# A change to a kernel

A Trainium2 kernel in raw Bass. Each change is traced through the code before it is run; then its result is given, and at the end why.

## The inputs

From the reference program:

~~~python
D_MODEL = 1024
BATCH = 1
SEQ = 128
DEPTH = 2
DEC_BATCH = 1
DEC_SEQ = 256
PAST_LEN = 128
GRID_W = 64
HA = 4
DHA = 64
A_W = HA * 2 * DHA
POOL_WINDOWS = (2, 4, 8, 16)
POOL_G = 4
POOL_GC = 128
POOL_W = POOL_G * POOL_GC
HC = 8
KVC = 2
REPC = HC // KVC
DHC = 64
WINDOW = 128
C_W = HC * DHC
N_BRANCH = 3
BRANCH_W = 512
QBLK = 128
SPLITS = (A_W, A_W, A_W, POOL_W, C_W, KVC * DHC, KVC * DHC)
IN_W = sum(SPLITS)
ROPE_BASE = 10000.0
ROT_HALF = 32
D_FF = 2816
N_EXP = 8
TOP_K = 2
D_FF_E = 1408
N_DENSE = (DEPTH + 1) // 2
N_MOE = DEPTH // 2
EPS = 1e-6
NEG_INF = -1e30
kernel_name = "hybrid_diffusion_prefix_step"
F32 = jnp.float32
_drawn_inputs = setup_inputs
def setup_inputs(seed: int = 0) -> dict:
    key = jax.random.key(seed)
    ks = iter(jax.random.split(key, 40))
    def nrm(shape, scale=1.0):
        return jax.random.normal(next(ks), shape, F32) * scale
    def gain(shape):
        return 1.0 + nrm(shape, 0.05)
    D = D_MODEL
    return {
        "x_prompt": nrm((BATCH, SEQ, D)),
        "x_sample": nrm((DEC_BATCH, DEC_SEQ, D)),
        "cache_diff_k": nrm((DEC_BATCH, DEPTH, PAST_LEN, HA, 2, DHA)),
        "cache_diff_v": nrm((DEC_BATCH, DEPTH, PAST_LEN, HA, 2 * DHA)),
        "cache_win_k": nrm((DEC_BATCH, DEPTH, PAST_LEN, KVC, DHC)),
        "cache_win_v": nrm((DEC_BATCH, DEPTH, PAST_LEN, KVC, DHC)),
        "c": nrm((DEC_BATCH, D)),
        "c_ctx": nrm((D,)),
        "w_ada": nrm((DEPTH, D, 6 * D), 0.5 * D ** -0.5),
        "b_ada": nrm((DEPTH, 6 * D), 0.01),
        "norm1_g": gain((DEPTH, D)),
        "norm2_g": gain((DEPTH, D)),
        "w_in": nrm((DEPTH, D, IN_W), D ** -0.5),
        "w_gate": nrm((DEPTH, D, N_BRANCH * D), D ** -0.5),
        "lam_p": nrm((DEPTH, 4, DHA), 0.1),
        "subln_g": gain((DEPTH, 2 * DHA)),
        "w_pool": nrm((DEPTH, POOL_G, POOL_GC, POOL_GC), POOL_GC ** -0.5),
        "pool_scale": gain((DEPTH, POOL_W)),
        "sink": nrm((DEPTH, HC), 0.5),
        "w_branch": nrm((DEPTH, N_BRANCH, BRANCH_W, D), BRANCH_W ** -0.5),
        "w_out": nrm((DEPTH, D, D), D ** -0.5),
        "w_ff_gate": nrm((N_DENSE, D, D_FF), D ** -0.5),
        "w_ff_up": nrm((N_DENSE, D, D_FF), D ** -0.5),
        "w_ff_down": nrm((N_DENSE, D_FF, D), D_FF ** -0.5),
        "w_router": nrm((N_MOE, D, N_EXP), D ** -0.5),
        "w_ex_gate": nrm((N_MOE, N_EXP, D, D_FF_E), D ** -0.5),
        "w_ex_up": nrm((N_MOE, N_EXP, D, D_FF_E), D ** -0.5),
        "w_ex_down": nrm((N_MOE, N_EXP, D_FF_E, D), D_FF_E ** -0.5),
        "final_g": gain((D,)),
    }
def setup_inputs(seed=0):
    import zlib
    import numpy as np
    out = dict(_drawn_inputs(seed))
    spreads = {}
    factors = {'cache_win_k': 3.122,
     'cache_win_v': 3.073,
     'b_ada': 2.898,
     'subln_g': 4.454,
     'pool_scale': 4.079,
     'sink': 22.681,
     'norm2_g': 2.674}
    for name, (base, spread) in spreads.items():
        noise = np.random.default_rng([zlib.crc32(name.encode()), seed]).standard_normal(out[name].shape)
        drawn = base * np.exp(spread * noise) if base else spread * noise
        out[name] = __import__('jax').numpy.asarray(drawn.astype(out[name].dtype))
    for name, factor in factors.items():
        out[name] = (out[name] * factor).astype(out[name].dtype)
    return out
~~~

## The kernel

This version passes the check below. Parts that the changes do not touch are left out, as marked.

~~~python
import math
from contextlib import ExitStack
import numpy as np
import concourse.bass as bass
from concourse import mybir
F32 = mybir.dt.float32
F32R = mybir.dt.float32r
ALU = mybir.AluOpType
ACT = mybir.ActivationFunctionType
X = mybir.AxisListType.X
P = 128
D = 1024
KD = D // P
DEPTH = 2
BLK = 3
T = BLK * P
# ... lines 17 to 23 left out
IN_W = 3 * A_COLS + 512 + HC * DHC + 2 * KVC * DHC
D_FF = 2816
F_U = 1408
# ... lines 27 to 32 stand in the diff
ORDER = (1, 0, 2)
N_MIX = N_WIN + 3 * 6 + 4
GU = KF
DOWN = ((0, 1), (2, 3), (4, 5), (6, 7), (8,), (9,), (10,))
UNIT = GU + len(DOWN)
assert N_MIX % RING == 0 and UNIT % RING == 0
BASE = (0, N_MIX + N_HALF * UNIT)
# ... lines 40 to 43 left out
N_ADA = 6 * D // P
ADA_RING = 2
R_BADA, R_N1, R_N2, R_PS, R_SUB, R_C, R_CTX, R_FIN, R_END = 0, 48, 56, 64, 68, 69, 77, 85, 93
SH1, SC1, G1, SH2, SC2, G2 = (8 * i for i in range(6))
def shape_constants():
    ident = np.eye(P, dtype=np.float32)
# ... lines 50 to 69 left out
    rope = np.zeros((P, 2, 2, 32), np.float32)
    for b in range(2):
        a = ang[b * P:(b + 1) * P].reshape(P, 32)
# ... lines 73 to 82 stand in the diff
    with ctx:
        top = [(nc.sbuf_base + 31) // 32 * 32]
        sb_end = nc.sbuf_base + nc.sbuf_bytes_remaining
        def at(name, cols, offset, dt=F32, shape=None):
            return nc.alloc_sbuf_tensor_at(name, [P] + list(shape or [cols]), dt, offset=offset)
        def place(name, shape, dt=F32):
            n = int(np.prod(shape)) * 4
            t = nc.alloc_sbuf_tensor_at(name, [P] + list(shape), dt, offset=top[0])
            top[0] += (n + 31) // 32 * 32
            return t
        def sem(name):
            return ctx.enter_context(nc.semaphore(name))
# ... lines 95 to 100 stand in the diff
        hlo = place("hlo", [KD, T], F32R)
        scratch_at = top[0]
        macc = place("macc", [KD, T])
        gbuf_at = top[0]
# ... lines 105 to 111 stand in the diff
        ones = place("ones", [P])
        epsc = place("epsc", [1])
        wpool = place("wpool", [4, P])
# ... lines 115 to 117 left out
        mods = place("mods", [DEPTH, N_ADA, 2])
# ... lines 119 to 121 left out
        nsink = place("nsink", [DEPTH, HC])
        lamp = place("lamp", [DEPTH, 2])
        neglam = place("neglam", [DEPTH])
# ... lines 125 to 130 stand in the diff
        qTA = place("qTA", [4, T])
        kTA = place("kTA", [4, 512])
        qTC = place("qTC", [4, T])
# ... lines 134 to 146 left out
        xtok = at("xtok", BLK * D, scratch_at, shape=[BLK, D])
        poolm = at("poolm", POOL_COLS, scratch_at, shape=[4, T + 2 * P])
        hidhi = at("hidhi", KF * T, shared, F32R, [KF, T])
# ... lines 150 to 156 stand in the diff
        assert top[0] <= sb_end, (top[0], sb_end)
        assert shared + 2 * KF * T * 4 + 6144 <= sb_end
        ident = cst[:, 0:P]
# ... lines 160 to 162 left out
        ps = ctx.enter_context(nc.psum_tensor("ps", [P, 8, 512], F32))
        def pair(g):
            return ps[:, 2 * g:2 * g + 2, 0:T]
        raw_in = [sem(f"raw_in{j}") for j in range(RING)]
        hi_done, lo_done, mm_done = sem("hi_done"), sem("lo_done"), sem("mm_done")
# ... lines 168 to 172 left out
        sq_done, ssq_done, xn_done, hf_done = sem("sq_done"), sem("ssq_done"), sem("xn_done"), sem("hf_done")
# ... lines 174 to 176 left out
        poolm_in, kv_out = sem("poolm_in"), sem("kv_out")
        pool_mm, pool_ev, pooly_mm = sem("pool_mm"), sem("pool_ev"), sem("pooly_mm")
        s_done, nmax_done, e_done, p_done = sem("s_done"), sem("nmax_done"), sem("e_done"), sem("p_done")
        tp_done, pt_evac, pv_done, o_evac = sem("tp_done"), sem("pt_evac"), sem("pv_done"), sem("o_evac")
        osq_done, oss_done, on_done = sem("osq_done"), sem("oss_done"), sem("on_done")
# ... lines 182 to 188 stand in the diff
        rms_done, orms_done = sem("rms_done"), sem("orms_done")
        lam_done, lam_sums, chain_p = sem("lam_done"), sem("lam_sums"), sem("chain_p")
        rt_sub, rt_exp, wrout_in = sem("rt_sub"), sem("rt_exp"), sem("wrout_in")
# ... lines 192 to 210 left out
        def _(sp):
            def halves(n, dst, src, axis_cols=None):
                if n >= RING:
                    sp.wait_ge(lo_done, n - RING + 1)
                for i in range(2):
                    sp.dma_start(dst[i], src[i]).then_inc(raw_in[n % RING], 16)
            def k_by_cols(n, w, k, c0, width):
                d = raw[:, n % RING, 0:k * width].rearrange("p (k c) -> p k c", k=k)
                s = w.rearrange("(k p) c -> p k c", p=P)[:, :, c0:c0 + width]
# ... lines 220 to 225 stand in the diff
                    n = l * N_ADA + j
                    if n >= ADA_RING:
                        sp.wait_ge(ada_used, n - ADA_RING + 1)
                    sp.dma_start(ada[:, n % ADA_RING], w[:, :, j * P:(j + 1) * P]).then_inc(ada_in[n % ADA_RING], 16)
            sp.dma_start(cst[:, :], const[:, 0:C_POOL]).then_inc(init_in, 16)
# ... lines 231 to 245 left out
            for l in range(DEPTH):
                for s in range(N_WIN):
                    k_by_cols(BASE[l] + s, a["w_in"][l], KD, 256 * s, 256)
                for o, br in enumerate(ORDER):
                    for half in range(2):
                        for j in range(2):
                            k_by_cols(gate_slot(l, o, half, j), a["w_gate"][l], KD,
                                      br * D + 512 * half + 256 * j, 256)
# ... lines 254 to 287 stand in the diff
            pool.memset(ones[:, :], 1.0).then_inc(ones_set, 1)
            def layer_loads(l):
                if l == 0:
                    pool.wait_ge(v_ev, 2)
                    pool.wait_ge(lam_done, DEPTH)
# ... lines 293 to 304 left out
                pool.dma_start(poolm[:, :, :].rearrange("p g c -> p (g c)"), const[:, C_POOL:C_POOL + POOL_COLS]).then_inc(poolm_in, 16)
            layer_loads(0)
# ... lines 307 to 312 stand in the diff
                pe.matmul(out, s[0], m[0], start=first, stop=False, **kw)
                pe.matmul(out, s[0], m[1], start=False, stop=False, **kw)
                return pe.matmul(out, s[1], m[0], start=False, stop=last, **kw)
# ... lines 316 to 470 left out
            def out_projection(l):
                pe.wait_ge(merged_ready, l + 1)
                pe.wait_ge(gate_evac, 12 * (l + 1))
                for j in range(4):
                    n = out_slot(l, j)
                    pe.wait_ge(lo_done, n + 1)
                    if j >= 2:
# ... lines 478 to 502 stand in the diff
                    for s in range(GU):
                        pe.wait_ge(lo_done, u * UNIT + (n0 + s + 1))
                        if s == 1:
                            pe.wait_ge(unit_done, u + u0)
# ... lines 507 to 543 left out
            for l in range(DEPTH):
# ... lines 545 to 549 left out
                branch(l, 1)
                attention(l, 1)
# ... lines 552 to 560 stand in the diff
                for k in range(KD):
                    mm = pe.transpose(ps[:, 2 * b + k // 4, (k % 4) * P:(k % 4 + 1) * P],
# ... lines 563 to 565 left out
        def _(act):
            copy = ACT.Copy
# ... lines 568 to 576 left out
            def modulate(i):
# ... lines 578 to 580 left out
                for k in range(KD):
                    for v, t in ((0, slice(P, T)), (1, slice(0, P))):
                        act.activation(macc[:, k, t], macc[:, k, t], ACT.Identity,
# ... lines 584 to 589 stand in the diff
                g = s % 2
                src = ps[:, 2 * g:2 * g + 2, :].rearrange("p a c -> p (a c)")[:, 0:BLK * 256].rearrange(
# ... lines 592 to 700 left out
            def units(l):
                n0 = BASE[l] + N_MIX
                h0 = 0 if l == 0 else N_HALF * GU
                with act.Fori(0, N_HALF if l == 0 else N_EXP) as u:
                    def unit_hi(s):
                        act.wait_ge(raw_in[s % RING], u * (32 * UNIT // RING) + 32 * ((n0 + s) // RING + 1))
                        act.wait_ge(mm_done, u * UNIT + (n0 + s - RING + 1))
                        used = len(DOWN[s - GU]) * D if GU <= s < UNIT else SLOT
                        act.activation(whi[:, s % RING, 0:used], raw[:, s % RING, 0:used], copy).then_inc(hi_done, 1)
                    for s in range(UNIT):
                        unit_hi(s + 2)
                        if s < GU:
                            act.wait_ge(mm_done, u * UNIT + (n0 + s + 1))
# ... lines 714 to 719 stand in the diff
            act.activation(cols[:, :, :], ps[:, 4, 0:256].rearrange("p (l c) -> p l c", l=2)[:, :, 0:R_END],
                           copy).then_inc(v_ev, 1)
            act.wait_ge(v_ev, 1)
            act.activation(silc[:, :, :], cols[:, 0, R_C:R_FIN].rearrange("p (v k) -> p v k", v=2),
                           ACT.Silu).then_inc(silc_ready, 1)
# ... lines 725 to 729 left out
            for l in range(DEPTH):
# ... lines 731 to 755 left out
                act.wait_ge(merge_done, 6 * (l + 1))
                act.activation(hhi[:, :, :], macc[:, :, :], copy).then_inc(mh_done, 1)
                for j in range(4):
                    hi(out_slot(l, j + 2))
# ... lines 760 to 772 stand in the diff
                act.activation(macc[:, k, :], macc[:, k, :], copy, scale=cols[:, 0, R_FIN + k:R_FIN + k + 1]
                               ).then_inc(chain_m, 1)
            for b in range(BLK):
# ... lines 776 to 779 left out
                dst = y_prompt[0] if b == 0 else y_sample[0, (b - 1) * P:b * P]
# ... lines 781 to 784 left out
        def _(dve):
            count = [0]
            def link(ins):
                count[0] += 1
                ins.then_inc(chain_v, 1)
                dve.wait_ge(chain_v, count[0])
            def lo(n):
                dve.wait_ge(hi_done, n + 1)
                dve.tensor_tensor(wlo[:, n % RING, :], raw[:, n % RING, :], whi[:, n % RING, :].bitcast(F32),
                                  ALU.subtract).then_inc(lo_done, 1)
            def normalise(i):
                dve.wait_ge(rms_done, i + 1)
# ... lines 797 to 803 stand in the diff
            def modulations(l):
                dve.wait_ge(ada_read, 1 + l * N_ADA // 2)
# ... lines 806 to 892 left out
            def residual(l, n, j):
                dve.wait_ge(mm_done, n + 1)
                for c in range(2):
                    m = 2 * j + c
                    for v, t in ((0, slice(P, T)), (1, slice(0, P))):
                        x = dve.scalar_tensor_tensor(xT[:, m, t], ps[:, 2 * (n % 2) + c, t], mods[:, l, G1 + m, v:v + 1],
# ... lines 899 to 927 stand in the diff
                per = 2 + (l == 1)
                c0 = 0 if l == 0 else N_HALF * GU * 2
                with dve.Fori(0, N_HALF if l == 0 else N_EXP) as u:
                    def unit_lo(s):
                        used = len(DOWN[s - GU]) * D if GU <= s < UNIT else SLOT
                        dve.wait_ge(hi_done, u * UNIT + (n0 + s + 1))
                        dve.tensor_tensor(wlo[:, s % RING, 0:used], raw[:, s % RING, 0:used],
                                          whi[:, s % RING, 0:used].bitcast(F32), ALU.subtract).then_inc(lo_done, 1)
                    def hop(ins, s, i):
                        ins.then_inc(chain_u, 1)
                        dve.wait_ge(chain_u, u * (GU * per) + (c0 + s * per + i))
                    for s in range(UNIT):
                        unit_lo(s + 2)
                        if s < GU:
                            dve.wait_ge(sil_done, u * GU + (h0 + s + 1))
                            hop(dve.tensor_tensor(val[:, s % 2, :], sil[:, s % 2, :], ps[:, 2 * (s % 2) + 1, 0:T], ALU.mult), s, 1)
                            if l == 1:
                                hop(dve.tensor_tensor(val[:, s % 2, :], val[:, s % 2, :], gbc[:, bass.ds(u, 1), :].rearrange("p a t -> p (a t)"), ALU.mult), s, 2)
                            hop(dve.tensor_copy(hidhi[:, s, :], val[:, s % 2, :]), s, per)
                            dve.tensor_tensor(hidlo[:, s, :], val[:, s % 2, :], hidhi[:, s, :].bitcast(F32),
                                              ALU.subtract).then_inc(hid_done, 1)
                    dve.wait_ge(mm_done, u * UNIT + (n0 + UNIT))
                    for m in range(KD):
                        for v, t, src in ((0, slice(P, T), ps[:, 2 + m // 2, (m % 2) * 256:(m % 2 + 1) * 256]),
                                          (1, slice(0, P), ps[:, 6 + m // 4, (m % 4) * P:(m % 4 + 1) * P])):
                            x = dve.scalar_tensor_tensor(xT[:, m, t], src, mods[:, l, G2 + m, v:v + 1], xT[:, m, t],
                                                         ALU.mult, ALU.add)
                    x.then_inc(unit_done, 1)
# ... lines 956 to 967 left out
            for l in range(DEPTH):
# ... lines 969 to 988 left out
                dve.tensor_tensor(hlo[:, :, :], macc[:, :, :], hhi[:, :, :].bitcast(F32), ALU.subtract).then_inc(merged_ready, 1)
                for j in range(4):
                    lo(out_slot(l, j + 2))
                    residual(l, out_slot(l, j), j)
# ... lines 993 to 1001 stand in the diff
        "sink", "w_branch", "w_out", "w_ff_gate", "w_ff_up", "w_ff_down", "w_router", "w_ex_gate", "w_ex_up",
        "w_ex_down", "final_g"]
# ... lines 1004 to 1014 left out
    const = shape_constants()
# ... lines 1016 to 1021 left out
~~~

## The check

Each version is built for the chip and then run in the instruction-level simulator with its race detector on. The run must end, and the outputs must be finite and agree with the reference within bounds. A version can fail by a data race, a semaphore race, a deadlock, NaN or inf, wrong values, a read of memory that it has not written, or a refusal by the build. The simulator fills memory that was never written with NaN and refuses most reads of bytes that still belong to an earlier tile. The race detector takes semaphore waits and drains, with what follows from them, as order. Queue order serves between TensorE's matmuls and transposes, except in the row-tile case below; on another engine it does not order a compute instruction's write after an earlier compute instruction's read, whatever the distance. It also counts as data races, when nothing orders them, two engines on one PSUM bank and 32-partition quadrant, reads included; two matmuls from different row tiles of one tiling mode into one bank and quadrant; and two Pool instructions in which different Q7 cores both read or both write the same 16 partitions, the cores being counted from each operand's start partition. A wait on an engine's compute instruction covers its earlier compute instructions. Most reads of SBUF or PSUM bytes last written under another tensor's name are refused, padding included.

## Change 1, to the kernel above

~~~diff
--- before.py
+++ after.py
@@ -27,6 +27,9 @@
 KF = F_U // P
 N_EXP = 8
 N_HALF = D_FF // F_U
+CAP = 160
+MAX_ROUNDS = -(-T // CAP)
+CW = KD * CAP
 RING = 3
 SLOT = 16 * P
 N_WIN = IN_W // 256
@@ -73,10 +76,15 @@
         rope[:, b, 0], rope[:, b, 1] = np.cos(a), np.sin(a)
     tri = np.zeros((P, 8, 8), np.float32)
     tri[:] = (np.arange(8)[None, :] < np.arange(8)[:, None])
+    before = (q[:, None] < q[None, :]).astype(np.float32)
+    slots = np.broadcast_to(np.arange(CAP, dtype=np.float32), (P, CAP))
+    slot_of_row = np.stack([q, q + P], 1).astype(np.float32)
     return np.concatenate([ident, mask.reshape(P, 256), rope.reshape(P, 128), tri.reshape(P, 64),
-                           pool.reshape(P, -1)], 1).astype(np.float32)
+                           pool.reshape(P, -1), before, slots, slot_of_row], 1).astype(np.float32)
 C_MASK, C_ROPE, C_TRI, C_POOL = 128, 384, 512, 576
 POOL_COLS = 4 * (T + 2 * P)
+C_SLOT = C_POOL + POOL_COLS
+SLOT_COLS = P + CAP + 2
 def prefix_step_kernel(nc, a, outs, const):
     y_prompt, y_sample, new_dk, new_dv, new_wk, new_wv = outs
     ctx = ExitStack()
@@ -95,6 +103,7 @@
         raw = place("raw", [RING, SLOT])
         whi = place("whi", [RING, SLOT], F32R)
         wlo = place("wlo", [RING, SLOT], F32R)
+        ada_at = top[0]
         ada = place("ada", [ADA_RING, KD, P])
         xT = place("xT", [KD, T])
         hhi = place("hhi", [KD, T], F32R)
@@ -105,7 +114,9 @@
         gbuf = place("gbuf", [4, T])
         oraw_at = top[0]
         oraw = place("oraw", [4, T])
+        ohi_at = top[0]
         ohi = place("ohi", [4, T], F32R)
+        olo_at = top[0]
         olo = place("olo", [4, T], F32R)
         rstd = place("rstd", [T])
         cst = place("cst", [C_POOL])
@@ -125,6 +136,11 @@
         small = place("small", [2, 10])
         rsm = place("rsm", [BLK, 16])
         gates = place("gates", [BLK, N_EXP])
+        posx = place("posx", [BLK, N_EXP + 1])
+        gwx = place("gwx", [BLK, N_EXP + 1])
+        gws = place("gws", [2, 2])
+        rounds = nc.alloc_sbuf_tensor_at("rounds", [P, 1], mybir.dt.int32, offset=top[0])
+        top[0] += 32
         shared = top[0]
         vtok = place("vtok", [BLK, 640])
         utok = place("utok", [BLK, 512])
@@ -150,7 +166,21 @@
         hidlo = at("hidlo", KF * T, shared + KF * T * 4, F32R, [KF, T])
         sil = at("sil", 2 * T, shared + 2 * KF * T * 4, shape=[2, T])
         val = at("val", 2 * T, shared + 2 * KF * T * 4 + 3072, shape=[2, T])
-        gbc = at("gbc", N_EXP * T, scratch_at, shape=[N_EXP, T])
+        prow = at("prow", N_EXP * T, scratch_at, shape=[N_EXP, T])
+        gat = at("gat", BLK * CAP + 96, ohi_at, F32R)
+        sct = at("sct", 2 * T, ohi_at + 2304, F32R, [2, T])
+        xgh = at("xgh", CW, olo_at, F32R)
+        ysb = at("ysb", CW + 96, oraw_at)
+        yhi = at("yhi", 2 * D, ada_at, F32R, [2, D])
+        ehh = at("ehh", KF * CAP, shared, F32R, [KF, CAP])
+        ehl = at("ehl", KF * CAP, shared + 4 * KF * CAP, F32R, [KF, CAP])
+        xgl = at("xgl", CW, shared + 8 * KF * CAP, F32R)
+        ylo = at("ylo", 2 * D, shared + 8 * KF * CAP + 4 * CW, F32R, [2, D])
+        esil = at("esil", 2 * CAP, gbuf_at + 1536, shape=[2, CAP])
+        evalu = at("evalu", 2 * CAP, gbuf_at + 1536 + 8 * CAP, shape=[2, CAP])
+        slotc = at("slotc", SLOT_COLS, gbuf_at + 1536 + 16 * CAP)
+        assert 1536 + 16 * CAP + 4 * SLOT_COLS <= 4 * 4 * T and 2304 + 8 * T <= 4 * 4 * T
+        htok = [x[:, :, :].rearrange("p k t -> p (k t)").rearrange("p (b d) -> p b d", b=BLK) for x in (hhi, hlo)]
         yout = at("yout", BLK * D, shared, shape=[BLK, D])
         rcmp = at("rcmp", 2 * BLK * 64, gbuf_at, shape=[2, BLK, 64])
         rope_t = at("rope_t", 256, oraw_at, shape=[2, 128])
@@ -182,7 +212,14 @@
         oh_done, o_ready = sem("oh_done"), sem("o_ready")
         gate_evac, merge_done = sem("gate_evac"), sem("merge_done")
         mh_done, merged_ready, out_evac = sem("mh_done"), sem("merged_ready"), sem("out_evac")
-        rt_done, gates_ready, gb_done, gbc_ready = sem("rt_done"), sem("gates_ready"), sem("gb_done"), sem("gbc_ready")
+        rt_done, gates_ready, sel_ready = sem("rt_done"), sem("gates_ready"), sem("sel_ready")
+        h2_tr, h2_hi, h2_lo, slotc_in, pos_mm = sem("h2_tr"), sem("h2_hi"), sem("h2_lo"), sem("slotc_in"), sem("pos_mm")
+        pos_ready, prow_mm, prow_ready, exp_init = sem("pos_ready"), sem("prow_mm"), sem("prow_ready"), sem("exp_init")
+        gat_ready, gather_done, xgh_done, xg_ready = sem("gat_ready"), sem("gather_done"), sem("xgh_done"), sem("xg_ready")
+        esil_done, ehid_done, ysb_done, gws_moved = sem("esil_done"), sem("ehid_done"), sem("ysb_done"), sem("gws_moved")
+        yt_done, yh_done, yl_done = sem("yt_done"), sem("yh_done"), sem("yl_done")
+        sc_done, sc_evac, sct_ready, round_done = sem("sc_done"), sem("sc_evac"), sem("sct_ready"), sem("round_done")
+        chain_e = sem("chain_e")
         sil_done, hid_done, unit_done = sem("sil_done"), sem("hid_done"), sem("unit_done")
         y_tr, y_ev, y_out = sem("y_tr"), sem("y_ev"), sem("y_out")
         chain_v, chain_u, chain_m = sem("chain_v"), sem("chain_u"), sem("chain_m")
@@ -220,6 +257,19 @@
                 halves(n, [d[:, 0:k // 2], d[:, k // 2:k]], [s[:, 0:k // 2], s[:, k // 2:k]])
                 if n - 2 in GATES:
                     modulation(1, PER_GATE * GATES.index(n - 2), PER_GATE)
+            def unit_slot(w, s):
+                j = s % RING
+                if s < GU:
+                    d = raw[:, j, :].rearrange("p (w k c) -> p w k c", w=2, k=KD)
+                    pieces = [(d[:, i], w[i][:, :, s * P:(s + 1) * P]) for i in range(2)]
+                else:
+                    f = DOWN[s - GU]
+                    d = raw[:, j, 0:len(f) * D].rearrange("p (k c) -> p k c", c=D)
+                    h = D // 2
+                    pieces = [(d[:, :, i * h:(i + 1) * h], w[2][:, f[0]:f[-1] + 1, i * h:(i + 1) * h])
+                              for i in range(2)]
+                for dst, src in pieces:
+                    sp.dma_start(dst, src).then_inc(raw_in[j], 16)
             def modulation(l, first, count):
                 w = a["w_ada"][l].rearrange("(k p) c -> p k c", p=P)
                 for j in range(first, first + count):
@@ -254,34 +304,32 @@
                         k_by_cols(branch_slot(l, o, half), a["w_branch"][l, br], 4, 512 * half, 512)
                 for j in range(4):
                     k_by_cols(out_slot(l, j), a["w_out"][l], KD, 256 * j, 256)
-                n0 = BASE[l] + N_MIX
-                with sp.Fori(0, N_HALF if l == 0 else N_EXP) as u:
-                    if l == 0:
-                        wg = a["w_ff_gate"][0][:, bass.ds(u * F_U, F_U)]
-                        wu = a["w_ff_up"][0][:, bass.ds(u * F_U, F_U)]
-                        wd = a["w_ff_down"][0][bass.ds(u * F_U, F_U), :]
-                    else:
-                        wg, wu, wd = (a[f"w_ex_{x}"][0, bass.ds(u, 1)].rearrange("e k c -> (e k) c")
-                                      for x in ("gate", "up", "down"))
-                    wg, wu, wd = (w.rearrange("(k p) c -> p k c", p=P) for w in (wg, wu, wd))
+                if l == 0:
+                    n0 = BASE[l] + N_MIX
+                    with sp.Fori(0, N_HALF) as u:
+                        w = [x.rearrange("(k p) c -> p k c", p=P) for x in (
+                            a["w_ff_gate"][0][:, bass.ds(u * F_U, F_U)], a["w_ff_up"][0][:, bass.ds(u * F_U, F_U)],
+                            a["w_ff_down"][0][bass.ds(u * F_U, F_U), :])]
+                        for s in range(UNIT):
+                            sp.wait_ge(lo_done, u * UNIT + (n0 + s - RING + 1))
+                            unit_slot(w, s)
+            n0 = BASE[1] + N_MIX
+            def expert(e):
+                return [a[f"w_ex_{x}"][0, e].rearrange("(k p) c -> p k c", p=P) if isinstance(e, int) else
+                        a[f"w_ex_{x}"][0, bass.ds(e, 1)].rearrange("e (k p) c -> p (e k) c", p=P)
+                        for x in ("gate", "up", "down")]
+            for s in range(RING):
+                sp.wait_ge(lo_done, n0 + s - RING + 1)
+                unit_slot(expert(0), s)
+            sp.wait_ge(pos_ready, 1)
+            n_rounds = sp.value_load(rounds[0:1, 0:1], min_val=1, max_val=MAX_ROUNDS)
+            with sp.Fori(0, n_rounds) as r:
+                with sp.Fori(0, N_EXP) as e:
+                    w, after = expert(e), expert(sp.snap((e + 1) % N_EXP, min_val=0, max_val=N_EXP - 1))
                     for s in range(UNIT):
-                        j = s % RING
-                        sp.wait_ge(lo_done, u * UNIT + (n0 + s - RING + 1))
-                        if s < GU:
-                            d = raw[:, j, :].rearrange("p (w k c) -> p w k c", w=2, k=KD)
-                            pieces = [(d[:, 0], wg[:, :, s * P:(s + 1) * P]), (d[:, 1], wu[:, :, s * P:(s + 1) * P])]
-                        else:
-                            f = DOWN[s - GU]
-                            d = raw[:, j, 0:len(f) * D].rearrange("p (k c) -> p k c", c=D)
-                            h = D // 2
-                            pieces = [(d[:, :, i * h:(i + 1) * h], wd[:, f[0]:f[-1] + 1, i * h:(i + 1) * h])
-                                      for i in range(2)]
-                        for dst, src in pieces:
-                            sp.dma_start(dst, src).then_inc(raw_in[j], 16)
-            for s in range(2):
-                n = BASE[1] + N_MIX + N_EXP * UNIT + s
-                halves(n, [raw[:, n % RING, i * 8:(i + 1) * 8] for i in range(2)],
-                       [a["w_router"][0, i * P:(i + 1) * P, :] for i in range(2)])
+                        sp.wait_ge(lo_done, r * (N_EXP * UNIT) + e * UNIT + (n0 + s + 1))
+                        sp.wait_ge(pos_ready, 1)
+                        unit_slot(w if s + RING < UNIT else after, (s + RING) % UNIT)
         @block.gpsimd
         def _(pool):
             pool.memset(epsc[:, :], EPS)
@@ -307,6 +355,8 @@
             pool.dma_start(wrout[:, :, :], a["w_router"][0].rearrange("(k p) e -> p k e", p=P)).then_inc(wrout_in, 16)
             pool.wait_ge(unit_done, 1 + N_HALF)
             layer_loads(1)
+            pool.wait_ge(merge_done, 6 * DEPTH)
+            pool.dma_start(slotc[:, :], const[:, C_SLOT:C_SLOT + SLOT_COLS]).then_inc(slotc_in, 16)
         @block.tensor
         def _(pe):
             def mm3(out, s, m, first, last, **kw):
@@ -478,25 +528,118 @@
                         pe.wait_ge(out_evac, 4 * l + j - 1)
                     wide(l, n, slot(n, KD), (hhi, hlo))
             def router():
-                pe.wait_ge(hf_done, 4)
+                pe.wait_ge(chain_m, 16 * 4)
                 pe.wait_ge(wrout_in, 16)
                 for b in range(BLK):
                     for k in range(KD):
                         mm = pe.matmul(ps[:, 6, b * N_EXP:(b + 1) * N_EXP], macc[:, k, b * P:(b + 1) * P],
                                        wrout[:, k, :], start=(k == 0), stop=(k == KD - 1))
                 mm.then_inc(rt_done, 1)
-                pe.wait_ge(gates_ready, 1)
-                pe.wait_ge(out_evac, 8)
+                for b in range(BLK):
+                    for k in range(KD):
+                        mm = pe.transpose(ps[:, 2 * b + k // 4, (k % 4) * P:(k % 4 + 1) * P],
+                                          macc[:, k, b * P:(b + 1) * P], ident)
+                mm.then_inc(h2_tr, 1)
+                pe.wait_ge(sel_ready, 1)
+                pe.wait_ge(slotc_in, 16)
+                for b in range(BLK):
+                    for c in range(b):
+                        pe.matmul(ps[:, 6, b * N_EXP:(b + 1) * N_EXP], ones[:, :], rsm[:, c, 0:8],
+                                  start=(c == 0), stop=False)
+                    pe.matmul(ps[:, 6, b * N_EXP:(b + 1) * N_EXP], slotc[:, 0:P], rsm[:, b, 0:8], start=(b == 0), stop=True)
+                for b in range(BLK):
+                    mm = pe.matmul(ps[:, 6, 24:32], ones[:, :], rsm[:, b, 0:8], start=(b == 0), stop=(b == BLK - 1))
+                mm.then_inc(pos_mm, 1)
+                pe.wait_ge(pos_ready, 1)
+                pe.wait_ge(h2_lo, 1)
                 for e in range(N_EXP):
                     for b in range(BLK):
-                        mm = pe.matmul(ps[:, e, b * P:(b + 1) * P], gates[:, b, e:e + 1].to_broadcast([P, P]),
+                        mm = pe.matmul(ps[:, e, b * P:(b + 1) * P], posx[:, b, e:e + 1].to_broadcast([P, P]),
                                        ident, start=True, stop=True)
-                mm.then_inc(gb_done, 1)
-                pe.wait_ge(gbc_ready, 1)
+                mm.then_inc(prow_mm, 1)
+                pe.wait_ge(prow_ready, 1)
+            def gather(weights):
+                for m in range(KD):
+                    for i, h in enumerate(htok):
+                        for b in range(BLK):
+                            mm = pe.matmul(ps[:, 2 + m // 3, (m % 3) * CAP:(m % 3 + 1) * CAP], h[:, b, m * P:(m + 1) * P],
+                                           gat[:, b * CAP:(b + 1) * CAP], start=(i + b == 0), stop=(i + b == BLK))
+                for c in range(2):
+                    for b in range(BLK):
+                        mm = pe.matmul(ps[:, 4, 2 * CAP + c:2 * CAP + c + 1],
+                                       gat[:, b * CAP + c * P:b * CAP + c * P + P].bitcast(F32), weights(b),
+                                       start=(b == 0), stop=(b == BLK - 1))
+                mm.then_inc(gather_done, 1)
+            def y_transposes(part, q4):
+                tail, half = part // 2, part % 2
+                for i in range(4):
+                    m = 4 * half + i
+                    mm = pe.transpose(ps[:, (2, 3, 4, 2)[part], i * P:(i + 1) * P],
+                                      ysb[:, m * CAP + tail * P:m * CAP + tail * P + P], ident)
+                mm.then_inc(yt_done, 1)
+            def scatter(m):
+                for i, (y, c) in enumerate(((yhi, 0), (ylo, 0), (yhi, 1), (ylo, 1))):
+                    mm = pe.matmul(ps[:, 2 + m % 3, 0:T], y[:, c, m * P:(m + 1) * P], sct[:, c, :],
+                                   start=(i == 0), stop=(i == 3))
+                mm.then_inc(sc_done, 1)
+            def scatter_steps(s, q):
+                if s == 1:
+                    pe.wait_ge(ysb_done, q + 1)
+                    y_transposes(0, q)
+                    y_transposes(1, q)
+                if s == 2:
+                    y_transposes(2, q)
+                if s == 3:
+                    pe.wait_ge(yl_done, 4 * q + 1)
+                    y_transposes(3, q)
+                if 4 <= s < 8:
+                    if s == 4:
+                        pe.wait_ge(yl_done, 4 * q + 4)
+                        pe.wait_ge(sct_ready, q + 1)
+                    for m in (2 * s - 8, 2 * s - 7):
+                        if m >= 3:
+                            pe.wait_ge(sc_evac, 8 * q + (m - 2))
+                        scatter(m)
+            def experts():
+                n0 = BASE[1] + N_MIX
+                n_rounds = pe.value_load(rounds[0:1, 0:1], min_val=1, max_val=MAX_ROUNDS)
+                pe.wait_ge(gat_ready, 1)
+                gather(lambda b: gwx[:, b, 0:1])
+                with pe.Fori(0, n_rounds) as r:
+                    with pe.Fori(0, N_EXP) as e:
+                        q = r * N_EXP + e
+                        pe.wait_ge(xg_ready, q + 1)
+                        for s in range(GU):
+                            pe.wait_ge(lo_done, q * UNIT + (n0 + s + 1))
+                            if s >= 2:
+                                pe.wait_ge(ehid_done, q * GU + (s - 1))
+                            w = [x[:, s % RING, :].rearrange("p (w k c) -> p w k c", w=2, k=KD) for x in (whi, wlo)]
+                            for j in range(2):
+                                for k in range(KD):
+                                    mm = mm3(ps[:, s % 2, j * CAP:(j + 1) * CAP], [y[:, j, k, :] for y in w],
+                                             [y[:, k * CAP:(k + 1) * CAP] for y in (xgh, xgl)], k == 0, k == KD - 1)
+                            mm.then_inc(mm_done, 1)
+                            scatter_steps(s, q)
+                        pe.wait_ge(sc_evac, 8 * q + 8)
+                        pe.wait_ge(gat_ready, q + 2)
+                        gather(lambda b: gwx[:, b, bass.ds(e + 1, 1)])
+                        for i, f in enumerate(DOWN):
+                            s = GU + i
+                            pe.wait_ge(lo_done, q * UNIT + (n0 + s + 1))
+                            pe.wait_ge(ehid_done, q * GU + GU)
+                            w = [x[:, s % RING, 0:len(f) * D].rearrange("p (k c) -> p k c", c=D) for x in (whi, wlo)]
+                            for c, kf in enumerate(f):
+                                for m in range(KD):
+                                    mm = mm3(ps[:, 5 + m // 3, (m % 3) * CAP:(m % 3 + 1) * CAP],
+                                             [y[:, c, m * P:(m + 1) * P] for y in w],
+                                             [y[:, kf, :] for y in (ehh, ehl)], kf == 0 and m % 3 == 0, kf == KF - 1,
+                                             skip_group_check=True)
+                            mm.then_inc(mm_done, 1)
+                for s in range(1, 8):
+                    scatter_steps(s, n_rounds * N_EXP)
             def units(l):
                 n0 = BASE[l] + N_MIX
-                h0 = 0 if l == 0 else N_HALF * GU
-                u0 = 1 + (0 if l == 0 else N_HALF)
+                h0, u0 = 0, 1
                 pe.wait_ge(h_ready, 2 * l + 2)
                 pe.wait_ge(out_evac, 4 * (l + 1))
                 with pe.Fori(0, N_HALF if l == 0 else N_EXP) as u:
@@ -552,9 +695,11 @@
                 branch(l, 2)
                 out_projection(l)
                 sum_squares(2 * l + 1)
-                if l == 1:
+                if l == 0:
+                    units(l)
+                else:
                     router()
-                units(l)
+                    experts()
             sum_squares(2 * DEPTH)
             pe.wait_ge(chain_m, 16 * 2 * DEPTH + KD)
             for b in range(BLK):
@@ -584,6 +729,8 @@
                                        scale=amul[:, l, which, k, v:v + 1],
                                        bias=mods[:, l, sh + k, v:v + 1]).then_inc(chain_m, 1)
                 act.wait_ge(chain_m, 16 * (i + 1))
+                if i == 3:
+                    return
                 act.activation(hhi[:, :, :], macc[:, :, :], copy).then_inc(hf_done, 1)
             def input_evac(l, s):
                 act.wait_ge(mm_done, BASE[l] + s + 1)
@@ -714,6 +861,52 @@
                             if s >= 2:
                                 act.wait_ge(hid_done, u * GU + (h0 + s - 1))
                             act.activation(sil[:, s % 2, :], ps[:, 2 * (s % 2), 0:T], ACT.Silu).then_inc(sil_done, 1)
+            def y_high(part):
+                rows = slice(0, P if part < 2 else CAP - P)
+                act.activation(yhi[rows, part // 2, (part % 2) * 512:(part % 2 + 1) * 512],
+                               ps[rows, (2, 3, 4, 2)[part], :], copy, scale=gws[rows, 0, part // 2:part // 2 + 1]
+                               ).then_inc(yh_done, 1)
+            def y_steps(s, q):
+                for part in {1: (0, 1), 2: (2,), 3: (3,)}.get(s, ()):
+                    act.wait_ge(yt_done, 4 * q + (part + 1))
+                    y_high(part)
+            def gathered(q, first=False):
+                act.wait_ge(gather_done, q + 2) if not first else act.wait_ge(gather_done, 1)
+                act.activation(gws[:, 0, :], gws[:, 1, :], copy).then_inc(gws_moved, 1)
+                act.activation(xgh[:, 0:6 * CAP].rearrange("p (a c) -> p a c", a=2), ps[:, 2:4, 0:3 * CAP], copy)
+                act.activation(xgh[:, 6 * CAP:CW], ps[:, 4, 0:2 * CAP], copy)
+                act.wait_ge(gws_moved, q + 2) if not first else act.wait_ge(gws_moved, 1)
+                act.activation(gws[:, 1, :], ps[:, 4, 2 * CAP:2 * CAP + 2], copy).then_inc(xgh_done, 1)
+            def experts():
+                n0 = BASE[1] + N_MIX
+                act.wait_ge(pos_ready, 1)
+                n_rounds = act.value_load(rounds[0:1, 0:1], min_val=1, max_val=MAX_ROUNDS)
+                act.wait_ge(exp_init, 1)
+                gathered(0, first=True)
+                with act.Fori(0, n_rounds) as r:
+                    with act.Fori(0, N_EXP) as e:
+                        q = r * N_EXP + e
+                        for s in range(UNIT):
+                            n = s + 2
+                            act.wait_ge(raw_in[n % RING], q * (32 * UNIT // RING) + 32 * ((n0 + n) // RING + 1))
+                            act.wait_ge(mm_done, q * UNIT + (n0 + n - RING + 1))
+                            used = len(DOWN[n - GU]) * D if GU <= n < UNIT else SLOT
+                            act.activation(whi[:, n % RING, 0:used], raw[:, n % RING, 0:used], copy).then_inc(hi_done, 1)
+                            if s < GU:
+                                act.wait_ge(mm_done, q * UNIT + (n0 + s + 1))
+                                if s >= 2:
+                                    act.wait_ge(ehid_done, q * GU + (s - 1))
+                                act.activation(esil[:, s % 2, :], ps[:, s % 2, 0:CAP], ACT.Silu).then_inc(esil_done, 1)
+                            y_steps(s, q)
+                            if s == GU:
+                                gathered(q)
+                        act.wait_ge(mm_done, q * UNIT + (n0 + UNIT))
+                        act.activation(ysb[:, 0:6 * CAP].rearrange("p (a c) -> p a c", a=2), ps[:, 5:7, 0:3 * CAP], copy)
+                        act.activation(ysb[:, 6 * CAP:CW], ps[:, 7, 0:2 * CAP], copy).then_inc(ysb_done, 1)
+                for s in range(1, 4):
+                    y_steps(s, n_rounds * N_EXP)
+                act.wait_ge(raw_in[2], n_rounds * (N_EXP * UNIT // RING * 32) + 32 * (n0 // RING + 1))
+                act.wait_ge(sc_evac, n_rounds * (8 * N_EXP) + 8)
             act.wait_ge(x_tr, 1)
             act.activation(xT[:, :, :], ps[:, :, 0:T], copy).then_inc(x_ev, 1)
             act.wait_ge(v_tr, 1)
@@ -760,13 +953,17 @@
                 act.wait_ge(out_evac, 4 * (l + 1))
                 square(2 * l + 1)
                 modulate(2 * l + 1)
-                if l == 1:
+                if l == 0:
+                    units(l)
+                else:
+                    act.wait_ge(h2_tr, 1)
+                    act.activation(htok[0].rearrange("p b d -> p (b d)"), ps[:, 0:6, :].rearrange("p a c -> p (a c)"), copy
+                                   ).then_inc(h2_hi, 1)
                     act.wait_ge(rt_sub, 1)
-                    act.activation(rsm[:, :, 8:16], rsm[:, :, 0:8], ACT.Exp).then_inc(rt_exp, 1)
-                    act.wait_ge(gb_done, 1)
-                    act.activation(gbc[:, :, :], ps[:, :, 0:T], copy).then_inc(gbc_ready, 1)
-                units(l)
-            act.wait_ge(unit_done, 1 + N_HALF + N_EXP)
+                    act.activation(rsm[:, :, 8:16], rsm[:, :, 8:16], ACT.Exp).then_inc(rt_exp, 1)
+                    act.wait_ge(prow_mm, 1)
+                    act.activation(prow[:, :, :], ps[:, :, 0:T], copy).then_inc(prow_ready, 1)
+                    experts()
             square(2 * DEPTH)
             act.wait_ge(xn_done, 5)
             for k in range(KD):
@@ -797,7 +994,7 @@
                 link(dve.reciprocal(rstd[:, :], rstd[:, :]))
                 dve.tensor_tensor(macc[:, :, :], xT[:, :, :], rstd[:, :].unsqueeze(1).to_broadcast([P, KD, T]),
                                   ALU.mult).then_inc(xn_done, 1)
-                if i < 2 * DEPTH:
+                if i < 3:
                     dve.wait_ge(hf_done, i + 1)
                     dve.tensor_tensor(hlo[:, :, :], macc[:, :, :], hhi[:, :, :].bitcast(F32),
                                       ALU.subtract).then_inc(h_ready, 1)
@@ -899,29 +1096,124 @@
                                                      xT[:, m, t], ALU.mult, ALU.add)
                 x.then_inc(out_evac, 1)
             def router():
-                lg = rsm[:, :, 0:8]
+                dve.memset(ysb[:, :], 0.0)
+                dve.memset(gws[:, :, :], 0.0)
+                dve.memset(gat[:, :].bitcast(F32), 0.0)
+                dve.memset(yhi[:, :, :].bitcast(F32), 0.0)
+                dve.memset(ylo[:, :, :].bitcast(F32), 0.0)
+                link(dve.memset(sct[:, :, :].bitcast(F32), 0.0))
+                dve.tensor_copy(gws[:, 0, :], gws[:, 1, :]).then_inc(exp_init, 1)
                 dve.wait_ge(rt_done, 1)
+                lg, ex, sel = rsm[:, :, 8:16], rsm[:, :, 8:16], rsm[:, :, 0:8]
                 link(dve.tensor_copy(lg, ps[:, 6, 0:BLK * 8].rearrange("p (b e) -> p b e", b=BLK)))
                 mx = small[:, 0, 0:BLK]
                 for b in range(BLK):
-                    mine = rsm[:, b, 0:8].unsqueeze(2).to_broadcast([P, 8, 8])
-                    other = rsm[:, b, 0:8].unsqueeze(1).to_broadcast([P, 8, 8])
+                    mine = lg[:, b, :].unsqueeze(2).to_broadcast([P, 8, 8])
+                    other = lg[:, b, :].unsqueeze(1).to_broadcast([P, 8, 8])
                     gt = rcmp[:, 0, b, :].rearrange("p (e j) -> p e j", e=8)
                     eq = rcmp[:, 1, b, :].rearrange("p (e j) -> p e j", e=8)
                     dve.tensor_tensor(gt, other, mine, ALU.is_gt)
                     link(dve.tensor_tensor(eq, other, mine, ALU.is_equal))
                     link(dve.tensor_tensor(eq, eq, tri.rearrange("p (e j) -> p e j", e=8), ALU.mult))
                     link(dve.tensor_tensor(gt, gt, eq, ALU.add))
-                    link(dve.tensor_reduce(gates[:, b, :], gt, X, ALU.add))
-                    link(dve.tensor_scalar(gates[:, b, :], gates[:, b, :], 1.5, None, ALU.is_lt))
+                    link(dve.tensor_reduce(sel[:, b, :], gt, X, ALU.add))
+                dve.tensor_scalar(sel, sel, 1.5, None, ALU.is_lt).then_inc(sel_ready, 1)
                 link(dve.tensor_reduce(mx, lg, X, ALU.max))
                 dve.tensor_tensor(lg, lg, mx.unsqueeze(2).to_broadcast([P, BLK, 8]), ALU.subtract).then_inc(rt_sub, 1)
+                dve.wait_ge(h2_hi, 1)
+                dve.tensor_tensor(htok[1].rearrange("p b d -> p (b d)"), ps[:, 0:6, :].rearrange("p a c -> p (a c)"),
+                                  htok[0].rearrange("p b d -> p (b d)").bitcast(F32), ALU.subtract).then_inc(h2_lo, 1)
+                dve.wait_ge(pos_mm, 1)
+                pos = ps[:, 6, 0:BLK * 8].rearrange("p (b e) -> p b e", b=BLK)
+                dve.tensor_reduce(small[:, 1, 0:1], ps[:, 6, 24:32], X, ALU.max)
+                link(dve.scalar_tensor_tensor(posx[:, :, 0:8], pos, 1.0, sel, ALU.add, ALU.mult))
+                link(dve.tensor_scalar(posx[:, :, 0:8], posx[:, :, 0:8], -1.0, None, ALU.add))
+                dve.tensor_scalar(posx[:, :, 8:9], posx[:, :, 0:1], -float(CAP), None, ALU.add)
+                for i in range(1, MAX_ROUNDS):
+                    dve.tensor_scalar(small[:, 1, 1 + i:2 + i], small[:, 1, 0:1], float(i * CAP), None, ALU.is_gt)
+                link(dve.memset(small[:, 1, 1:2], 1.0))
+                link(dve.tensor_reduce(small[:, 1, 8:9], small[:, 1, 1:1 + MAX_ROUNDS], X, ALU.add))
+                dve.tensor_copy(rounds[:, :], small[:, 1, 8:9]).then_inc(pos_ready, 1)
+                dve.wait_ge(pos_ready, 1)
+                gather_matrix(lambda b: posx[:, b, 0:1])
                 dve.wait_ge(rt_exp, 1)
-                link(dve.tensor_tensor(gates[:, :, :], gates[:, :, :], rsm[:, :, 8:16], ALU.mult))
-                link(dve.tensor_reduce(mx, gates[:, :, :], X, ALU.add))
+                g8 = gwx[:, :, 0:8]
+                link(dve.tensor_tensor(g8, ex, sel, ALU.mult))
+                link(dve.tensor_reduce(mx, g8, X, ALU.add))
                 link(dve.reciprocal(mx, mx))
-                dve.tensor_tensor(gates[:, :, :], gates[:, :, :], mx.unsqueeze(2).to_broadcast([P, BLK, 8]),
-                                  ALU.mult).then_inc(gates_ready, 1)
+                link(dve.tensor_tensor(g8, g8, mx.unsqueeze(2).to_broadcast([P, BLK, 8]), ALU.mult))
+                dve.tensor_copy(gwx[:, :, 8:9], gwx[:, :, 0:1]).then_inc(gates_ready, 1)
+            def gather_matrix(pos):
+                for b in range(BLK):
+                    x = dve.tensor_scalar(gat[:, b * CAP:(b + 1) * CAP], slotc[:, P:P + CAP], pos(b), None, ALU.is_equal)
+                x.then_inc(gat_ready, 1)
+            def y_low(s, q):
+                for part in {1: (0, 1), 2: (2,), 3: (3,)}.get(s, ()):
+                    rows = slice(0, P if part < 2 else CAP - P)
+                    c = slice((part % 2) * 512, (part % 2 + 1) * 512)
+                    dve.wait_ge(yh_done, 4 * q + (part + 1))
+                    dve.scalar_tensor_tensor(ylo[rows, part // 2, c], ps[rows, (2, 3, 4, 2)[part], :],
+                                             gws[rows, 0, part // 2:part // 2 + 1],
+                                             yhi[rows, part // 2, c].bitcast(F32), ALU.mult, ALU.subtract
+                                             ).then_inc(yl_done, 1)
+            def scattered(s, q):
+                if 4 <= s < 8:
+                    for m in (2 * s - 8, 2 * s - 7):
+                        dve.wait_ge(sc_done, 8 * q + (m + 1))
+                        for v, t in ((0, slice(P, T)), (1, slice(0, P))):
+                            x = dve.scalar_tensor_tensor(xT[:, m, t], ps[:, 2 + m % 3, t], mods[:, 1, G2 + m, v:v + 1],
+                                                         xT[:, m, t], ALU.mult, ALU.add)
+                        x.then_inc(sc_evac, 1)
+            def gathered_low(wait):
+                wait()
+                dve.tensor_tensor(xgl[:, 0:6 * CAP].rearrange("p (a c) -> p a c", a=2), ps[:, 2:4, 0:3 * CAP],
+                                  xgh[:, 0:6 * CAP].rearrange("p (a c) -> p a c", a=2).bitcast(F32), ALU.subtract)
+                dve.tensor_tensor(xgl[:, 6 * CAP:CW], ps[:, 4, 0:2 * CAP], xgh[:, 6 * CAP:CW].bitcast(F32),
+                                  ALU.subtract).then_inc(xg_ready, 1)
+            def experts():
+                n0 = BASE[1] + N_MIX
+                n_rounds = dve.value_load(rounds[0:1, 0:1], min_val=1, max_val=MAX_ROUNDS)
+                dve.memset(small[:, 0, 0:1], 0.0).then_inc(ysb_done, 1)
+                dve.memset(small[:, 0, 1:2], 0.0).then_inc(sct_ready, 1)
+                gathered_low(lambda: dve.wait_ge(xgh_done, 1))
+                with dve.Fori(0, n_rounds) as r:
+                    with dve.Fori(0, N_EXP) as e:
+                        q = r * N_EXP + e
+                        dve.wait_ge(gather_done, q + 1)
+                        gather_matrix(lambda b: posx[:, b, bass.ds(e + 1, 1)])
+                        for s in range(UNIT):
+                            n = s + 2
+                            used = len(DOWN[n - GU]) * D if GU <= n < UNIT else SLOT
+                            dve.wait_ge(hi_done, q * UNIT + (n0 + n + 1))
+                            dve.tensor_tensor(wlo[:, n % RING, 0:used], raw[:, n % RING, 0:used],
+                                              whi[:, n % RING, 0:used].bitcast(F32), ALU.subtract).then_inc(lo_done, 1)
+                            if s < GU:
+                                dve.wait_ge(esil_done, q * GU + (s + 1))
+                                dve.tensor_tensor(evalu[:, s % 2, :], esil[:, s % 2, :], ps[:, s % 2, CAP:2 * CAP],
+                                                  ALU.mult).then_inc(chain_e, 1)
+                                dve.wait_ge(chain_e, q * (2 * GU) + (2 * s + 1))
+                                dve.tensor_copy(ehh[:, s, :], evalu[:, s % 2, :]).then_inc(chain_e, 1)
+                                dve.wait_ge(chain_e, q * (2 * GU) + (2 * s + 2))
+                                dve.tensor_tensor(ehl[:, s, :], evalu[:, s % 2, :], ehh[:, s, :].bitcast(F32),
+                                                  ALU.subtract).then_inc(ehid_done, 1)
+                            y_low(s, q)
+                            scattered(s, q)
+                            if s == 8:
+                                for c in range(2):
+                                    x = dve.tensor_scalar(sct[:, c, :], prow[:, bass.ds(e, 1), :].rearrange("p a t -> p (a t)"),
+                                                          slotc[:, P + CAP + c:P + CAP + c + 1], None, ALU.is_equal)
+                                x.then_inc(sct_ready, 1)
+                            if s == GU:
+                                gathered_low(lambda: dve.wait_ge(xgh_done, q + 2))
+                    dve.wait_ge(gat_ready, r * N_EXP + (N_EXP + 1))
+                    dve.wait_ge(sct_ready, r * N_EXP + (N_EXP + 1))
+                    dve.tensor_scalar(posx[:, :, :], posx[:, :, :], -float(CAP), None, ALU.add)
+                    dve.tensor_scalar(slotc[:, P + CAP:P + CAP + 2], slotc[:, P + CAP:P + CAP + 2], float(CAP), None,
+                                      ALU.add).then_inc(round_done, 1)
+                    dve.wait_ge(round_done, r + 1)
+                for s in range(1, 8):
+                    y_low(s, n_rounds * N_EXP)
+                    scattered(s, n_rounds * N_EXP)
             def units(l):
                 n0 = BASE[l] + N_MIX
                 h0 = 0 if l == 0 else N_HALF * GU
@@ -993,9 +1285,11 @@
                 if l == 0:
                     modulations(1)
                 normalise(2 * l + 1)
-                if l == 1:
+                if l == 0:
+                    units(l)
+                else:
                     router()
-                units(l)
+                    experts()
             normalise(2 * DEPTH)
 _INS = ["x_prompt", "x_sample", "cache_diff_k", "cache_diff_v", "cache_win_k", "cache_win_v", "c", "c_ctx",
         "w_ada", "b_ada", "norm1_g", "norm2_g", "w_in", "w_gate", "lam_p", "subln_g", "w_pool", "pool_scale",
~~~

### Trace

1. The diff, in order.
- Constants: `CAP`=160, `MAX_ROUNDS`=ceil(384/160)=3, `CW`=1280. `before`, `slots` and `slot_of_row` are appended to `const`.
- Placement: `posx`, `gwx`, `gws` and `rounds` are new. Overlays go on ada (`yhi`), oraw (`ysb`), ohi (`gat`, `sct`), olo (`xgh`), gbuf (`esil`, `evalu`, `slotc`), macc (`prow`) and the shared area.
- Semaphores: `gb_done` and `gbc_ready` go, about thirty arrive, and `gates_ready` stays.
- SP: `unit_slot`, a prefetch of three slots, then a dynamic round loop over experts.
- Pool: a DMA of `slotc` after `merge_done`.
- PE: `router` transposes h2 and counts positions; `experts` gathers, multiplies and scatters.
- ACT: evacuations, `gathered`, `y_steps`. DVE: router arithmetic, gather matrices, hidden values, scatter adds.
- `hf_done` and `h_ready` are no longer raised for index 3.

2. Do the overlays fit? `ysb` takes 1376*4=5504 of 6144 bytes. `gat` takes 576*4=2304, and `sct` runs from 2304 to 5376. `xgh` takes 5120. `yhi` takes 8192, exactly ada's 2*8*128*4. In gbuf, rcmp ends at 1536, `esil` at 2816, `evalu` at 4096, and `slotc` (290 columns) at 5256. `ylo` ends at shared+27392, inside the old hidlo extent. Fits. The waits protecting outputs staged in the shared area are left out.

3. Weight ring. RING=3, UNIT=18, N_MIX=33, BASE[1]=69, n0=102. SP prefetches s=0,1,2 after `lo_done` 100, 101, 102. Loop s=0 waits for 103 and loads slot 3 into ring 0. ACT at s=0 takes n=2 and waits for `raw_in[2]` >= 32*(104//3+1)=1120; ring 2 has had 35 loads, which is 1120. At q=1 the value grows by 192=6*32. The last trip leaves slots 0, 1, 2 of the next expert, and ACT's final wait covers ring 2. Counts agree.

4. Router PSUM. The h2 transposes fill banks 0 to 5 and the logits are in bank 6. Could residual reads of banks 0 to 5 still run? PE waits for `chain_m` 64, raised by ACT after `xn_done`, which follows the DVE residuals. The position matmuls rewrite bank 6 after `sel_ready`, which follows the logit copy. The totals occupy columns 24:32 in the same bank; their start clears bits only, as the Trainium skill's PSUM page says, so finished positions keep their data.

5. Positions and rounds. Unselected rows get (pos+1)*0-1=-1 and match no slot. `small[:, 1, 1:4]` holds 1, count>160, count>320, all behind links before the reduce. `posx` column 8 is column 0 minus 160, which is the right gather for the next round. At a round's end `posx` falls by 160 while the slot rows rise by 160. Values agree. The readers of `rounds` each wait for `pos_ready`.

6. Expert PSUM. Gate/up use banks 0/1, gathers and scatters banks 2 to 4, down banks 5 to 7. At s=5, m=3 PE waits for `sc_evac` 8q+1; DVE raises that at s=4. At s=7, m=7 it needs 8q+5, raised at DVE s=6. No cycle. Down starts only m=0, 3, 6 at kf=0, so the other columns find clear bits and overwrite. Banks 5 to 7 are evacuated before the next down because PE waits for `ysb_done` q+1 at s=1, with DVE's initial increment giving the offset of one.

7. Tail rows. Transposing columns 128:256 of m=7 ends at 1376, inside the zeroed `ysb`. Only 32 rows of `yhi[:, 1]` and `ylo[:, 1]` are written; the rest were zeroed, so a `sct` match for slots 160 and above adds nothing. First-trip `gws` and `sct` are zero too.

8. `gws` reuse on ACT: row 0 is rewritten after `gather_done`, which follows `sc_evac` and thus DVE's and ACT's use of it. Row 1 is rewritten after `gws_moved`, counts 1 then q+2. Closed.

9. Who writes `gwx`, and does its first reader wait? DVE's router runs `gather_matrix(lambda b: posx[:, b, 0:1])`, ending in `x.then_inc(gat_ready, 1)`. Only after that comes `dve.wait_ge(rt_exp, 1)`, followed by `link(dve.tensor_tensor(g8, ex, sel, ALU.mult))`, the reduce, the reciprocal, the normalising multiply into `g8`, and `dve.tensor_copy(gwx[:, :, 8:9], gwx[:, :, 0:1]).then_inc(gates_ready, 1)`.
PE's `experts` does `pe.wait_ge(gat_ready, 1)` and then `gather(lambda b: gwx[:, b, 0:1])`, whose last six matmuls read `gwx` column 0. `gat_ready`=1 precedes every write of `gwx`.

10. Could another PE wait carry the order? PE has `sel_ready`, `slotc_in`, `pos_ready`, `h2_lo` and `prow_ready`. The DVE ones among them are raised before the `gwx` writes. `prow_ready` is raised by ACT, which waited for `h2_tr`, `rt_sub` and `prow_mm`; none follows the gate arithmetic. ACT's Exp comes before the DVE arithmetic and says nothing about its completion. The hunk removes `pe.wait_ge(gates_ready, 1)`, and neither PE's new router nor its `experts`, both fully printed, waits for it. `value_load` of `rounds` reads other bytes. So the writes of `gwx[:, :, 0:8]` on DVE and the first read on PE have no order between them.

11. Later gathers: column e+1 is read after `gat_ready` q+2, raised by DVE after the gate writes, so only the first gather is exposed. In time, PE also sits behind ACT's 3072-element `prow` copy and 48 gather matmuls, so the bytes would probably have landed and the numbers may well be finite. The detector judges by waits, and none exists.

12. Weighing. Ring counts, banks, tails and rounds hold on the printed lines. The unordered `gwx` pair is present on every schedule, with an unwritten read possible only if PE gets far ahead. The forecast is a data race on `gwx` between DVE's gate normalisation and PE's first weight gather.

Verdict before the run: it fails with a data race (chance of passing: 7 in 100).

### Result

The version failed with a data race.

~~~text
RaceCondition: Single-core race (core 0)
READ(gwx_80) without proper synchronization with prior op WRITE(gwx_80) which is DVE instruction #803, but this READ is only synchronized with DVE instructions through #799.
Prior Instruction I-12085 : DVE TensorTensor wait:S[chain_v]>=291 out=[dt.float32@gwx_80_set:[[27, 128], [9, 3], [1, 8]]] in=[dt.float32@gwx_80_set:[[27, 128], [9, 3], [1, 8]], dt.float32@small_76_set:[[20, 128], [1, 3], [0, 8]]] op=AluOpType.mult  update:S[chain_v]++1
Current Instruction I-7994 :  PE Matmult out=[dt.float32@ps_set+2368:[[4096, 128], [1, 1]]] in=[dt.float32@gwx_80_set:[[27, 128], [1, 1]], dt.float32@gat_107_set:[[576, 128], [1, 128]]] start_tensor_calc=True stop_tensor_calc=False tile_size=(128, 128) tile_position=(0, 0) 
~~~

## Trying a fix

Steps 9 and 10 found this fault. I-12085, DVE instruction #803, is the normalising multiply into `g8`; I-7994 is the first weight matmul in `gather`, ordered only through DVE #799. The removed wait on `gates_ready` must return before that gather; step 11 covers later gathers.

~~~diff
--- before.py
+++ after.py
@@ -605,4 +605,5 @@
                 n_rounds = pe.value_load(rounds[0:1, 0:1], min_val=1, max_val=MAX_ROUNDS)
                 pe.wait_ge(gat_ready, 1)
+                pe.wait_ge(gates_ready, 1)
                 gather(lambda b: gwx[:, b, 0:1])
                 with pe.Fori(0, n_rounds) as r:
~~~

`gates_ready` is raised by the copy into `gwx` column 8, after the linked multiply, so the wait orders all of `gwx` before the first gather. DVE reaches that copy through `rt_exp`, which needs nothing from this gather, so no cycle appears. One increment meets a count of 1. The remaining risk is a fault in the round loop that this early race hid; the counts printed there agree. Chance of passing: 86 in 100.

The patched version passed the check.

The run confirms that the returned wait cures the race and that, in this check, no fault hidden behind it in the round loop showed. The patched version was not run on a chip. The gather and scatter scheme stays whole. The wait stands before the whole first gather, so its 48 matmuls on `htok`, which do not read `gwx`, can no longer overlap the gate arithmetic.

## Why change 1 failed

The deciding rule, from the message and the Trainium skill's architecture overview, is that engines are ordered only through semaphores and that unsynchronised access to one memory is a hazard. Before the change, `pe.wait_ge(gates_ready, 1)` protected PE's reads of `gates`. A chip is exposed to stale or unnormalised weights, though PE's later start probably hides it in most runs (not run).

The trace in hindsight. Steps 9 and 10 decided it. Step 9 set the first `gat_ready` before every write of `gwx`, and step 10 showed that no other PE wait on DVE or ACT covers those writes.

The recounts agree: raw_in 1120, 48 gather matmuls and six weight matmuls, `ylo` ending at shared+27392. Step 1's "about thirty" semaphores are 26, a loose estimate.

Step 2 left the waits over staged outputs to left-out lines. The patched version keeps those waits, the bank reuse of steps 4 and 6 and the ring waits that step 3 counted, so all of them satisfy this check there. Step 11's timing remark, that the bytes "would probably have landed", remains not run.

To carry over. When a change replaces a consumer's wait with one on a new semaphore, list every operand the consumer reads and find where the producer raises that semaphore relative to each write. Here `gat_ready` covered `gat` but not `gwx`, and the increment on `gates_ready` was left with no waiter in the printed lines.
